# Regrouping of the FFN column tiles (4/9/9), with an earlier prefetch of the first seven-product tile's weight sums and a per-group prefetch table

A Trainium2 kernel in Tile, reviewed for correctness before it was run.

## The reference

~~~python
import math
import jax, jax.numpy as jnp
from jax import lax
import numpy as np
D_MODEL = 1024
BATCH = 1
SEQ = 512
DEPTH = 2
DA_HEADS = 4
DA_QK_DIM = 64
DA_V_DIM = 2 * DA_QK_DIM
RET_HEADS = 4
RET_QK_DIM = 64
RET_V_DIM = 64
RET_CHUNK = 128
SC_WIDTH = 256
SC_GROUPS = 4
CONV_W = 3
D_FF = 2816
REL_BUCKETS = 32
REL_MAX_DIST = 128
ROPE_THETA = 10000.0
Q_BLOCK = 128
EPS = 1e-6
N_BRANCH = 3
DA_QK_W = DA_HEADS * 2 * DA_QK_DIM
DA_V_W = DA_HEADS * DA_V_DIM
RET_QK_W = RET_HEADS * RET_QK_DIM
RET_V_W = RET_HEADS * RET_V_DIM
IN_SPLITS = (DA_QK_W, DA_QK_W, DA_V_W,
             RET_QK_W, RET_QK_W, RET_V_W, RET_V_W,
             SC_WIDTH, SC_WIDTH, SC_WIDTH,
             N_BRANCH * D_MODEL)
IN_WIDTH = 2 * DA_QK_W + DA_V_W + 2 * RET_QK_W + 2 * RET_V_W + 3 * SC_WIDTH + N_BRANCH * D_MODEL
kernel_name = "hybrid_gated_diffattn_retention_shortconv"
def rmsnorm(x, g):
    xf = x.astype(jnp.float32)
    y = xf * lax.rsqrt(jnp.mean(xf * xf, axis=-1, keepdims=True) + EPS)
    return (y * g.astype(jnp.float32)).astype(x.dtype)
def causal_dwconv(x, w, b):
    S = x.shape[1]
    K = w.shape[0]
    xp = jnp.pad(x, ((0, 0), (K - 1, 0), (0, 0)))
    y = b + xp[:, 0:S] * w[0]
    for k in range(1, K):
        y = y + xp[:, k:k + S] * w[k]
    return y
def rel_bucket(n):
    max_exact = REL_BUCKETS // 2
    nf = jnp.maximum(n, 1).astype(jnp.float32)
    large = max_exact + (jnp.log(nf / max_exact) / math.log(REL_MAX_DIST / max_exact)
                         * (REL_BUCKETS - max_exact)).astype(jnp.int32)
    large = jnp.minimum(large, REL_BUCKETS - 1)
    return jnp.where(n < max_exact, n, large)
def rotary(x, pos):
    d = x.shape[-1]
    half = d // 2
    inv = ROPE_THETA ** (-jnp.arange(half, dtype=jnp.float32) / half)
    ang = pos.astype(jnp.float32)[:, None] * inv[None, :]
    cos = jnp.cos(ang)[None, :, None, :]
    sin = jnp.sin(ang)[None, :, None, :]
    xf = x.astype(jnp.float32)
    x1, x2 = xf[..., :half], xf[..., half:]
    return jnp.concatenate([x1 * cos - x2 * sin, x2 * cos + x1 * sin], axis=-1)
def diff_attention(q, k, v, lam, bias_dist):
    B, S, H = q.shape[0], q.shape[1], q.shape[2]
    qh = jnp.transpose(q, (0, 2, 3, 1, 4)).astype(jnp.float32)
    kh = jnp.transpose(k, (0, 2, 3, 1, 4)).astype(jnp.float32)
    vh = jnp.transpose(v, (0, 2, 1, 3)).astype(jnp.float32)
    kpos = jnp.arange(S)
    neg = jnp.finfo(jnp.float32).min
    def block(i):
        start = i * Q_BLOCK
        qb = lax.dynamic_slice_in_dim(qh, start, Q_BLOCK, axis=3)
        dist = (start + jnp.arange(Q_BLOCK))[:, None] - kpos[None, :]
        bias = jnp.transpose(bias_dist[jnp.maximum(dist, 0)], (2, 0, 1)).astype(jnp.float32)
        s = jnp.einsum('bhmqd,bhmkd->bhmqk', qb, kh) + bias[None, :, None]
        s = jnp.where(dist >= 0, s, neg)
        p = jax.nn.softmax(s, axis=-1)
        a = p[:, :, 0] - lam * p[:, :, 1]
        return jnp.einsum('bhqk,bhke->bhqe', a, vh)
    out = lax.map(block, jnp.arange(S // Q_BLOCK))
    return jnp.transpose(out, (1, 0, 3, 2, 4)).reshape(B, S, H, -1)
def retention(q, k, v):
    B, S, H, dk = q.shape
    dv = v.shape[-1]
    C = RET_CHUNK
    N = S // C
    lg = jnp.log(1.0 - 2.0 ** (-5.0 - jnp.arange(H, dtype=jnp.float32)))
    to_chunks = lambda t: jnp.transpose(t.astype(jnp.float32).reshape(B, N, C, H, t.shape[-1]), (0, 3, 1, 2, 4))
    qc, kc, vc = to_chunks(q), to_chunks(k), to_chunks(v)
    idx = jnp.arange(C, dtype=jnp.float32)
    diff = idx[:, None] - idx[None, :]
    d_intra = jnp.where(diff[None] >= 0, jnp.exp(lg[:, None, None] * jnp.maximum(diff, 0.0)[None]), 0.0)
    inner = jnp.einsum('bhncd,bhnjd->bhncj', qc, kc) * d_intra[None, :, None]
    inner = jnp.einsum('bhncj,bhnje->bhnce', inner, vc)
    k_dec = kc * jnp.exp(lg[:, None] * (C - 1 - idx)[None])[None, :, None, :, None]
    kv = jnp.einsum('bhncd,bhnce->nbhde', k_dec, vc)
    chunk_decay = jnp.exp(lg * C)[None, :, None, None]
    def step(R, kv_n):
        return R * chunk_decay + kv_n, R
    _, R_prev = lax.scan(step, jnp.zeros((B, H, dk, dv), jnp.float32), kv)
    q_dec = qc * jnp.exp(lg[:, None] * (idx + 1.0)[None])[None, :, None, :, None]
    cross = jnp.einsum('bhncd,nbhde->bhnce', q_dec, R_prev)
    o = inner + cross
    return jnp.transpose(o, (0, 2, 3, 1, 4)).reshape(B, S, H, dv)
def setup_inputs(seed: int = 0) -> dict:
    key = jax.random.key(seed)
    ks = jax.random.split(key, 24)
    f32 = jnp.float32
    nrm = lambda k, shape, s: jax.random.normal(k, shape, f32) * s
    gain = lambda k, shape: 1.0 + 0.05 * jax.random.normal(k, shape, f32)
    return {
        "x": nrm(ks[0], (BATCH, SEQ, D_MODEL), 1.0),
        "rel_bias": nrm(ks[1], (REL_BUCKETS, DA_HEADS), 0.5),
        "norm_mix_g": gain(ks[2], (DEPTH, D_MODEL)),
        "w_in": nrm(ks[3], (DEPTH, D_MODEL, IN_WIDTH), D_MODEL ** -0.5),
        "b_gate": nrm(ks[4], (DEPTH, N_BRANCH * D_MODEL), 0.02),
        "da_q_norm_g": gain(ks[5], (DEPTH, DA_QK_DIM)),
        "da_k_norm_g": gain(ks[6], (DEPTH, DA_QK_DIM)),
        "da_lambda": nrm(ks[7], (DEPTH, 4, DA_QK_DIM), 0.1),
        "da_subln_g": gain(ks[8], (DEPTH, DA_V_DIM)),
        "ret_norm_g": gain(ks[9], (DEPTH, RET_V_DIM)),
        "sc_conv_w": nrm(ks[10], (DEPTH, CONV_W, SC_WIDTH), CONV_W ** -0.5),
        "sc_conv_b": nrm(ks[11], (DEPTH, SC_WIDTH), 0.02),
        "w_branch_da": nrm(ks[12], (DEPTH, DA_V_W, D_MODEL), DA_V_W ** -0.5),
        "w_branch_ret": nrm(ks[13], (DEPTH, RET_V_W, D_MODEL), RET_V_W ** -0.5),
        "w_branch_sc": nrm(ks[14], (DEPTH, SC_WIDTH, D_MODEL), SC_WIDTH ** -0.5),
        "w_out": nrm(ks[15], (DEPTH, D_MODEL, D_MODEL), 0.5 * D_MODEL ** -0.5),
        "norm_ffn_g": gain(ks[16], (DEPTH, D_MODEL)),
        "w_ffn_in": nrm(ks[17], (DEPTH, D_MODEL, 2 * D_FF), D_MODEL ** -0.5),
        "ffn_conv_w": nrm(ks[18], (DEPTH, CONV_W, D_FF), CONV_W ** -0.5),
        "ffn_conv_b": nrm(ks[19], (DEPTH, D_FF), 0.02),
        "w_ffn_out": nrm(ks[20], (DEPTH, D_FF, D_MODEL), 0.5 * D_FF ** -0.5),
    }
def reference(x, rel_bias, norm_mix_g, w_in, b_gate, da_q_norm_g, da_k_norm_g, da_lambda,
              da_subln_g, ret_norm_g, sc_conv_w, sc_conv_b, w_branch_da, w_branch_ret,
              w_branch_sc, w_out, norm_ffn_g, w_ffn_in, ffn_conv_w, ffn_conv_b, w_ffn_out):
    B, S, D = x.shape
    pos = jnp.arange(S)
    bias_dist = rel_bias[rel_bucket(pos)]
    offs = np.cumsum(IN_SPLITS)[:-1].tolist()
    for l in range(DEPTH):
        h = rmsnorm(x, norm_mix_g[l])
        proj = jnp.einsum('bsd,de->bse', h, w_in[l])
        (da_q, da_k, da_v, r_q, r_k, r_v, r_g,
         sc_b, sc_c, sc_x, gate_pre) = jnp.split(proj, offs, axis=-1)
        lam_init = 0.8 - 0.6 * math.exp(-0.3 * l)
        lp = da_lambda[l].astype(jnp.float32)
        lam = jnp.exp(jnp.sum(lp[0] * lp[1])) - jnp.exp(jnp.sum(lp[2] * lp[3])) + lam_init
        q = rmsnorm(da_q.reshape(B, S, DA_HEADS, 2, DA_QK_DIM), da_q_norm_g[l]) * (DA_QK_DIM ** -0.5)
        k = rmsnorm(da_k.reshape(B, S, DA_HEADS, 2, DA_QK_DIM), da_k_norm_g[l])
        v = da_v.reshape(B, S, DA_HEADS, DA_V_DIM)
        o_da = diff_attention(q, k, v, lam, bias_dist)
        o_da = (rmsnorm(o_da, da_subln_g[l]) * (1.0 - lam_init)).astype(x.dtype).reshape(B, S, DA_V_W)
        rq = rotary(r_q.reshape(B, S, RET_HEADS, RET_QK_DIM), pos)
        rk = rotary(r_k.reshape(B, S, RET_HEADS, RET_QK_DIM), pos) * (RET_QK_DIM ** -0.5)
        rv = r_v.reshape(B, S, RET_HEADS, RET_V_DIM)
        o_ret = rmsnorm(retention(rq, rk, rv), ret_norm_g[l]).reshape(B, S, RET_V_W)
        o_ret = (o_ret * jax.nn.silu(r_g.astype(jnp.float32))).astype(x.dtype)
        o_sc = sc_b * causal_dwconv(sc_c * sc_x, sc_conv_w[l], sc_conv_b[l])
        gates = jax.nn.sigmoid((gate_pre + b_gate[l]).astype(jnp.float32)).astype(x.dtype)
        gates = gates.reshape(B, S, N_BRANCH, D)
        y = (gates[:, :, 0] * jnp.einsum('bse,ed->bsd', o_da, w_branch_da[l])
             + gates[:, :, 1] * jnp.einsum('bse,ed->bsd', o_ret, w_branch_ret[l])
             + gates[:, :, 2] * jnp.einsum('bse,ed->bsd', o_sc, w_branch_sc[l]))
        x = x + jnp.einsum('bsd,de->bse', y, w_out[l])
        h = rmsnorm(x, norm_ffn_g[l])
        gu = jnp.einsum('bsd,df->bsf', h, w_ffn_in[l])
        g_ff, u_ff = gu[..., :D_FF], gu[..., D_FF:]
        g_ff = causal_dwconv(g_ff, ffn_conv_w[l], ffn_conv_b[l])
        x = x + jnp.einsum('bsf,fd->bsd', jax.nn.silu(g_ff) * u_ff, w_ffn_out[l])
    return x
_drawn_inputs = setup_inputs
def setup_inputs(seed=0):
    import zlib
    import numpy as np
    out = dict(_drawn_inputs(seed))
    spreads = {}
    factors = {'b_gate': 8.0,
     'da_q_norm_g': 3.538,
     'da_k_norm_g': 3.935,
     'da_subln_g': 3.94,
     'ret_norm_g': 4.405,
     'sc_conv_b': 7.136,
     'ffn_conv_b': 7.273}
    for name, (base, spread) in spreads.items():
        noise = np.random.default_rng([zlib.crc32(name.encode()), seed]).standard_normal(out[name].shape)
        drawn = base * np.exp(spread * noise) if base else spread * noise
        out[name] = __import__('jax').numpy.asarray(drawn.astype(out[name].dtype))
    for name, factor in factors.items():
        out[name] = (out[name] * factor).astype(out[name].dtype)
    return out
~~~

## The kernel before

This version passed the check below.

Parts that the change does not touch are left out, as marked.

~~~python
import math
from contextlib import ExitStack
import numpy as np
import concourse.bass as bass
import concourse.tile as tile
from concourse import mybir
from concourse.masks import make_identity
from concourse._compat import with_exitstack
F32 = mybir.dt.float32
F32R = mybir.dt.float32r
I32 = mybir.dt.int32
AF = mybir.ActivationFunctionType
ALU = mybir.AluOpType
AX = mybir.AxisListType
PSUM = bass.MemoryType.PSUM
DRAM = bass.MemoryType.DRAM
P = 128
D = 1024
S = 512
DEPTH = 2
KT = D // P
ST = S // P
H = 4
DFF = 2816
FT = DFF // P
GROUPS = (5, 9, 8)
AHEAD = (3, 2, 2)
EARLY = (2, 5)
HALF = S // 2
BUCKETS = 32
MAX_DIST = 128
EPS = 1e-6
BIG = 1.0e30
NTU = 30
STATS = 2
WARM = 11
SINGLE = 1
FILL = 80
SOME = 5
COVER = 3.9
DONE = object()
HL = 3
NN = 9
G_MIX, G_FFN, B_GATE, G_Q, G_K, G_SUB, G_RET = 0, 8, 16, 40, 41, 42, 43
SC_W, SC_B, FF_W, FF_B, NPAR = 44, 50, 52, 118, 140
@with_exitstack
def trunk(ctx, tc, xT, wr, wh, wt, wda, wret, wsc, wo, wf, w2, par, lamp, relb, onehot, mask, rope, gtab, out):
    nc = tc.nc
    V, A, G, T = nc.vector, nc.scalar, nc.gpsimd, nc.tensor
    cp = ctx.enter_context(tc.tile_pool(name="cp", bufs=1))
    wp = ctx.enter_context(tc.tile_pool(name="wp", bufs=3))
    tp = ctx.enter_context(tc.tile_pool(name="tp", bufs=1))
    sp = ctx.enter_context(tc.tile_pool(name="sp", bufs=4))
    ctx.enter_context(tc.tile_pool(name="edge", bufs=1, side="right")).tile([P, 8], F32, name="edge")
    phase = [None]
    pm = ctx.enter_context(tc.tile_pool(name="pm", bufs=4, space=PSUM))
    pa = ctx.enter_context(tc.tile_pool(name="pa", bufs=4, space=PSUM))
    dr = ctx.enter_context(tc.tile_pool(name="dr", bufs=1, space=DRAM))
    def temp(name, w=S):
        return tp.tile([P, w], F32, tag="s", name=name, bufs=6, padded_shape=[P, S])
    def gslot(name):
        return phase[0].tile([P, S], F32, tag="g", name=name, bufs=9)
    def pairN(name):
        return tp.tile([P, 2, S], F32R, tag="N", name=name, bufs=NN)
    def pairA(name, w=S):
        return phase[0].tile([P, 2, w], F32R, tag="aT", name=name, bufs=2, padded_shape=[P, 2, S])
    def slotX(name):
        return tp.tile([P, 2, S], F32R, tag="x", name=name, bufs=KT)
    def wide(name, dt=F32R):
        return tp.tile([P, ST, 256], dt, tag="N", name=name, bufs=NN)
    def run(steps):
        for _ in steps:
            pass
    def weave(first, second):
        due = 0.0
        for _ in first:
            due += COVER
            while due > 0.0:
                cost = next(second, None)
                if cost is None:
                    break
                due -= cost
        run(second)
    def staggered(tasks):
        t = 0
        while tasks:
            live = []
            for start, task in tasks:
                if start <= t and next(task, DONE) is DONE:
                    continue
                live.append((start, task))
            tasks = live
            t += 1
            yield
    def small(n, name):
        return sp.tile([P, n], F32, tag=f"s{n}", name=name, bufs=8)
    def main(name):
        return pm.tile([P, S], F32, tag="main", name=name)
    def aux(name):
        return pa.tile([P, S], F32, tag="aux", name=name)
    starting = [True]
    def ordered(i):
        if starting[0]:
            tc.keep_in_program_order(i)
        return i
    def load_w(src, name):
        n = int(np.prod(src.shape[1:]))
        with tc.high_priority():
            raw = wp.tile([P, n], F32, tag="raw", bufs=4, name="raw_" + name, padded_shape=[P, D])
            ordered(nc.sync.dma_start(raw if len(src.shape) == 2 else raw.rearrange("p (b n) -> p b n", b=src.shape[1]), src))
        return raw
    def split_w(raw, name):
        n = int(np.prod(raw.shape[1:]))
        with tc.high_priority():
            tag, bufs = ("", HL) if 2 * n > D else ("b", 2)
            hi, lo = [
                wp.tile([P, n], F32R, tag=t + tag, name=f"{t}_{name}", padded_shape=[P, D if n > D // 2 else D // 2], bufs=bufs)
                for t in ("hi", "lo")
            ]
            flat = len(raw.shape) == 2
            h, w = [t if flat else t.rearrange("p (b n) -> p b n", b=raw.shape[1]) for t in (hi, lo)]
            A.copy(h, raw)
            V.tensor_tensor(w, raw, h.bitcast(F32), ALU.subtract)
        return hi, lo
    def weights(src, name):
        return split_w(load_w(src, name), name)
    def mm3(o, a, b, start, stop, more=False, queue=False):
        for i, (p, q) in enumerate(((0, 0), (0, 1), (1, 0))):
            t = T.matmul(o, a[p], b[q], start=start and i == 0, stop=stop and i == 2, skip_group_check=more)
            if queue:
                tc.keep_in_program_order(t)
    def split(src, hi, lo, g=None):
        if g is None:
            A.copy(hi, src)
            V.tensor_tensor(lo, src, hi.bitcast(F32), ALU.subtract)
        else:
            A.activation(hi, src, AF.Copy, scale=g)
            V.scalar_tensor_tensor(lo, src, g, hi.bitcast(F32), ALU.mult, ALU.subtract)
        return hi, lo
    def split2(src, t, g=None):
        n = src.shape[-1]
        return split(src, t[:, 0, :n], t[:, 1, :n], g)
    ident = cp.tile([P, P], F32, name="ident")
    ones = cp.tile([P, P], F32, name="ones")
    cp.tile([P, FILL], F32, name="fill")
    x = [cp.tile([P, S], F32, name=f"x{k}") for k in range(KT)]
    mask_t = cp.tile([P, P], F32, name="mask_t")
    make_identity(nc, ident)
    G.memset(ones, 1.0)
    warm = cp.tile([P, 32], F32, name="warm")
    A.activation(warm[:, 0:1], ones[:, 0:1], AF.Tanh)
    ps = pa.tile([P, S], F32, tag="aux", name="ps_warm")
    for _ in range(WARM):
        T.matmul(ps[:, :P], ones, ones, start=True, stop=True)
    pars = [cp.tile([P, NPAR], F32, name=f"par{l}") for l in range(DEPTH)]
    with tc.high_priority():
        ordered(nc.sync.dma_start(pars[0], par[0]))
    def load_x(k):
        with tc.high_priority():
            ordered(nc.sync.dma_start(x[k], xT[:, k]))
    gtab_t = cp.tile([P, ST, 8], F32, name="gtab_t")
    def constants():
        for l in range(1, DEPTH):
            nc.sync.dma_start(pars[l], par[l])
        nc.sync.dma_start(gtab_t, gtab)
        nc.sync.dma_start(mask_t, mask)
    line = dr.tile([H, 640], F32, name="line")
    def biases():
        rb = cp.tile([BUCKETS + 1, 16], F32, name="rb")[:, :H]
        V.memset(rb[BUCKETS : BUCKETS + 1], -BIG)
        G.dma_start(rb[:BUCKETS], relb)
        for a, b in ((0, 512), (512, 640)):
            oh = temp(f"oh{a}", b - a)[: BUCKETS + 1]
            G.dma_start(oh, onehot[:, a:b])
            ps = aux(f"psb{a}")
            T.matmul(ps[:H, : b - a], rb, oh, start=True, stop=True)
            row = temp(f"line{a}", b - a)[:H]
            V.tensor_copy(row, ps[:H, : b - a])
            G.dma_start(line[:, a:b], row)
    pads = [cp.tile([P, S + 2], F32, name=f"pad{i}") for i in range(2)]
    for t in pads:
        G.memset(t[:, 0:2], 0.0)
    def rsqrt(f, v, n, name):
        t = sp.tile([P, n], F32, tag=f"nt{n}", name=f"nt{name}", bufs=2)
        V.tensor_scalar(t.bitcast(I32), v.bitcast(I32), 1, None, ALU.logical_shift_right)
        V.tensor_scalar(f.bitcast(I32), t.bitcast(I32), -1.0, float(0x5F3759DF), ALU.mult, ALU.add)
        for _ in range(3):
            V.scalar_tensor_tensor(t, f, -0.5, f, ALU.mult, ALU.mult)
            V.tensor_tensor(t, t, v, ALU.mult)
            V.scalar_tensor_tensor(f, t, 1.5, f, ALU.add, ALU.mult)
    def split_x(l, which, name, k):
        return split2(x[k], slotX(f"xs{k}{name}"), pars[l][:, which + k : which + k + 1])
    def norm_x(name):
        *_, last = norm_steps(name)
        return last
    pinned, turned, late = [False], [None], ExitStack()
    def begin(i):
        if pinned[0]:
            tc.keep_in_program_order(i)
        return i
    def norm_steps(name):
# ... lines 202 to 208 left out
        for st in range(ST):
            i = T.matmul(ps[:, st : st + 1], ss[:, st * P : (st + 1) * P], ones[:, 0:1], start=True, stop=True)
            if not st:
                begin(i)
        yield i
        ms = small(4, f"ms{name}")
        V.tensor_scalar(ms, ps[:, 0:4], 1.0 / D, EPS, ALU.mult, ALU.add)
        r = sp.tile([P, 4], F32, tag="r", name=f"r{name}", bufs=2)
        rsqrt(r, ms, 4, name)
        pr = transposes(lambda st: r[:, st : st + 1].broadcast_to([P, P]), f"pr{name}")
        rB = sp.tile([P, S], F32, tag="rB", name=f"rB{name}", bufs=1)
        A.copy(rB, pr)
        yield r, rB
    def project(xg, ps, w, at=None, between=None):
        for k, xk in enumerate(xg):
# ... lines 224 to 227 left out
            sl = slice(k * P, (k + 1) * P)
            mm3(ps, (w[0][:, sl], w[1][:, sl]), xk, k == 0, k == len(xg) - 1)
    def rms_cols(sq, n, scale, name):
        ms = small(n, f"ms{name}")
# ... lines 232 to 236 left out
    def transposes(src, name):
        ps = aux(name)
        for st in range(ST):
            i = T.transpose(ps[:, st * P : (st + 1) * P], src(st), ident)
            if not st:
                begin(i)
        turned[0] = i
# ... lines 244 to 248 left out
    def layer(l):
        with tc.tile_pool(name=f"mix{l}", bufs=1, reuse_waits="tile", side="right") as mp:
            phase[0] = mp
            mix(l, mp)
        with tc.tile_pool(name=f"ffn{l}", bufs=1, reuse_waits="tile", side="right") as fp:
            ffn(l, fp)
    def mix(l, mp):
        pt = pars[l]
        L = f"L{l}"
        klz = mp.tile([P, 2, S], F32R, name=f"klz{L}")
        state = mp.tile([P, 2, ST - 1, P], F32R, name=f"state{L}")
        qz = [mp.tile([P, ST, 2, P], F32R, name=f"qz{a}{L}") for a in range(2)]
        rope_t = mp.tile([P, 2, ST, 64], F32, name=f"rope{L}")
        bias_t = mp.tile([P, H, S], F32, name=f"bias{L}")
# ... lines 263 to 276 left out
        def natural(src, w, name, evacuate):
            ps = [main(f"pn{name}{st}")[:, :w] for st in range(ST)]
            for u in range(4):
                for ks in (((2 * u,), (2 * u + 1,)) if u < SINGLE and len(xg) < KT else ((2 * u, 2 * u + 1),)):
                    new = range(len(xg), max(len(xg), KT if ks[-1] == 5 else ks[-1] + 1))
                    for k in new:
                        load_x(k)
# ... lines 284 to 288 left out
                    hi, lo = split_w(raw, f"n{name}{ks[0]}")
                    if len(xg) == KT:
                        starting[0] = False
                    for st in range(ST):
# ... lines 293 to 320 left out
        for _ in range(STATS):
            next(first)
        if not l:
            for _ in range(3 - STATS):
                next(first)
# ... lines 326 to 333 left out
        rqk = sp.tile([P, ST, 2, 2], F32, tag="rqk", name=f"rqk{L}", bufs=2)
# ... lines 335 to 337 left out
        rret = sp.tile([P, ST, 8], F32, tag="rret", name=f"rret{L}", bufs=2)
        V.tensor_tensor(rret, gtab_t, r.unsqueeze(2).broadcast_to([P, ST, 8]), ALU.mult)
        run(first)
        if not l:
            biases()
        tables()
# ... lines 344 to 350 left out
        nlam = sp.tile([P, 1], F32, tag="nlam", name=f"nlam{L}", bufs=2)
        V.tensor_tensor(nlam, ls[:, 1:2], ls[:, 0:1], ALU.subtract)
        V.tensor_scalar(nlam, nlam, -lam_init, None, ALU.add)
        rv = [pairN(f"rv{b}{L}").rearrange("p a (s e) -> p a s e", s=2) for b in range(2)]
        sg = wide(f"sg{L}", F32)
        def evacuate_rvg(st, ps):
# ... lines 357 to 361 left out
        def head_chunk(h):
            nat = wide(f"nat{h}{L}", F32)
            v = pairN(f"v{h}{L}")
            ms = small(16, f"msqk{h}{L}")
            def evacuate(st, ps):
# ... lines 367 to 383 left out
        def attention(h):
            while not ready[h]:
                next(rest)
            nat, v = qkv[h]
            halves = slice(0, 64), slice(64, P)
            gq, gk = pt[:, G_Q : G_Q + 1], pt[:, G_K : G_K + 1]
            qs2, kh2 = pairN(f"q{h}{L}"), pairN(f"k{h}{L}")
            ps = transposes(lambda st: nat[:, st, 0:P], f"pt0{h}{L}")
            for m in range(2):
                a, b = halves[m], halves[1 - m]
                A.activation(qs2[a, m], ps[a], AF.Copy, scale=gq[a])
                V.scalar_tensor_tensor(qs2[b, m], ps[a], gq[a], qs2[a, m].bitcast(F32), ALU.mult, ALU.subtract)
            ps = transposes(lambda st: nat[:, st, P : 2 * P], f"pt1{h}{L}")
            for m in range(2):
                a, b = halves[m], halves[1 - m]
                A.activation(kh2[a, m], ps[a], AF.Copy, scale=gk[a])
                A.activation(kh2[b, m], ps[a], AF.Copy, scale=gk[a])
# ... lines 401 to 403 left out
            o = mp.tile([P, S], F32, tag="o", name=f"o{h}{L}", bufs=2)
            zs = sp.tile([P, 4], F32, tag="zs", name=f"zs{h}{L}", bufs=2)
            ms = sp.tile([P, 4], F32, tag="mso", name=f"mso{h}{L}", bufs=2)
            st_ = [{} for _ in range(ST)]
            def scores(i):
                W = (i + 1) * P
# ... lines 410 to 431 left out
            def turn(i):
                W = (i + 1) * P
# ... lines 434 to 474 left out
            ps = transposes(lambda st: o[:, st * P : (st + 1) * P], f"pto{h}{L}")
            om[h] = split2(ps, pairN(f"om{h}{L}"), pt[:, G_SUB : G_SUB + 1])
            yield
        kn = (wide(f"knh{L}"), wide(f"knl{L}"))
        def retention(p):
# ... lines 480 to 483 left out
            for c in (p, 2 + p):
                ps = transposes(lambda st: rr[st][:, c * P : (c + 1) * P], f"ptr{c}{L}")
                rT.append(split2(ps, pairN(f"rT{c}{L}")))
            rq, rk = rT
            for hh in range(2):
# ... lines 489 to 495 left out
            R = temp(f"R{p}{L}", 3 * P)
# ... lines 497 to 511 left out
            PT = [None, None]
# ... lines 513 to 520 left out
                    pS.rearrange("p (n i) -> p n i", n=ST),
                    mask_t.unsqueeze(1).broadcast_to([P, ST, P]),
                    ALU.mult,
                )
                PT[b] = split2(d_, pairA(f"PT{p}{b}{L}"))
            def values(b):
                po = aux(f"por{p}{b}{L}").rearrange("p (n h a e) -> p n h a e", n=2, h=2, a=2)
                for n in (2 * b, 2 * b + 1):
                    ns = slice(n * P, (n + 1) * P)
                    on = po[:, n % 2]
                    for hh in range(2):
                        hs = slice((2 * p + hh) * 64, (2 * p + hh + 1) * 64)
                        cols = slice((n % 2 * 2 + hh) * P, (n % 2 * 2 + hh + 1) * P)
                        T.matmul(on[:, hh], PT[b][0][:, cols], rv[b][:, :, n % 2, hs], start=hh == 0, stop=False)
                        T.matmul(on[:, hh, 0], PT[b][1][:, cols], rv[b][:, 0, n % 2, hs], start=False, stop=n == 0 and hh == 1)
                    if n:
                        mm3(on[:, :, 0], (rq[0][:, ns], rq[1][:, ns]), (state[:, 0, n - 1], state[:, 1, n - 1]), False, True)
                oh = ov[:, 2 * b : 2 * b + 2]
                A.copy(oh, po[:, :, :, 0])
                V.tensor_tensor(oh, oh, po[:, :, :, 1], ALU.add)
            scores(0)
            yield
            scores(1)
            yield
            values(0)
            yield
            values(1)
            o8 = o.rearrange("p (g d) -> p g d", d=64)
            sq = temp(f"sqr{p}{L}")
            sqv = sq.rearrange("p (g d) -> p g d", d=64)
            A.activation(sqv, o8, AF.Square)
            f = rms_cols(sqv, 8, 1.0 / 64, f"r{p}{L}")
            yield
            fv = f.rearrange("p (n a) -> p n a", a=2)
            V.tensor_tensor(fv, fv, rh.unsqueeze(2).broadcast_to([P, ST, 2]), ALU.mult)
            V.tensor_tensor(o8, o8, f.unsqueeze(2).broadcast_to([P, 8, 64]), ALU.mult)
            onv = o.rearrange("p (n e) -> p n e", n=ST)
            V.tensor_tensor(onv, onv, sg[:, :, es], ALU.mult)
            yield
            yield
            ps = transposes(lambda st: o[:, st * P : (st + 1) * P], f"ptor{p}{L}")
            om[4 + p] = split2(ps, mp.tile([P, 2, S], F32R, name=f"omr{p}{L}"), pt[:, G_RET : G_RET + 1])
            yield
        def proj_T(u, name):
            w = weights(wt[l, u], f"t{L}{u}")
            ps = main(f"pt{name}")
            project(xg, ps, w)
            return ps
        def shortconv(j):
            ev = []
            for b in (1, 2, 0):
                if ev:
                    yield 5.2
                e = gslot(f"sc{b}{j}{L}")
                V.tensor_tensor(e, proj_T(2 * b + j, f"sc{b}{j}{L}"), rB, ALU.mult)
                ev.append(e)
            padt = pads[j]
            V.tensor_tensor(padt[:, 2 : S + 2], ev[0], ev[1], ALU.mult)
            y = gslot(f"scy{j}{L}")
            wc = SC_W + 3 * j
            conv(y, padt, lambda t: pt[:, wc + t : wc + t + 1], pt[:, SC_B + j : SC_B + j + 1])
            V.tensor_tensor(y, y, ev[2], ALU.mult)
            om[6 + j] = split2(y, pairN(f"oms{j}{L}"))
            yield 5.2
        bh = sp.tile([P, 24], F32, tag="bh", name=f"bh{L}", bufs=1)
        V.tensor_scalar(bh, pt[:, B_GATE : B_GATE + 24], 0.5, None, ALU.mult)
        def gate(b, d):
            j = b * KT + d
            t = gslot(f"gt{j}{L}")
            V.tensor_tensor(t, proj_T(6 + j, f"g{j}{L}"), rB, ALU.mult)
            A.activation(t, t, AF.Tanh, bias=bh[:, j : j + 1], scale=0.5)
            return t
        def branch(t, d, b, w, ks, mats):
            ps = main(f"pb{d}{b}{L}")
            for n, k in enumerate(ks):
                sl = slice(k * P, (k + 1) * P)
                mm3(ps, (w[0][:, sl], w[1][:, sl]), mats[n], n == 0, n == len(ks) - 1)
            V.scalar_tensor_tensor(t, t, 1.0, ps, ALU.add, ALU.mult)
        acc = [None] * KT
        def side(b, src, mats):
            for d in range(KT):
                t = gate(b, d)
                yield 5.2
                if d % 2 == 0:
                    w = weights(src[l, d // 2], f"b{b}{L}{d}")
                branch(t, d, b, w, range(2 * (d % 2), 2 * (d % 2) + 2), mats())
                if acc[d] is None:
                    acc[d] = t
                else:
                    V.tensor_tensor(acc[d], acc[d], t, ALU.add)
                yield 1.3
        ready = [False] * H
        def filler():
            side2 = side(2, wsc, lambda: om[6:8])
            def some(n):
                for _ in range(n):
                    yield next(side2)
            between = (shortconv(0), shortconv(1), some(SOME))
            for h in range(H):
                yield from head_chunk(h)
                ready[h] = True
                if h < H - 1:
                    yield from between[h]
            yield from side2
            yield from side(1, wret, lambda: om[4:6])
        rest = filler()
        weave(staggered([(4 * p, retention(p)) for p in range(2)] + [(6 + 8 * h, attention(h)) for h in range(H)]), rest)
        y = []
        for d in range(KT):
            t = gate(0, d)
            branch(t, d, 0, weights(wda[l, d], f"bd{L}{d}"), range(4), om[0:4])
            V.tensor_tensor(t, acc[d], t, ALU.add)
            y.append(split2(t, pairN(f"y{d}{L}")))
        for e in range(KT):
            w = weights(wo[l, e], f"o{L}{e}")
            ps = main(f"po{e}{L}")
            project(y, ps, w)
            V.scalar_tensor_tensor(x[e], ps, 0.5, x[e], ALU.mult, ALU.add)
    def ffn(l, fp):
        pt = pars[l]
        L = f"L{l}"
        xg = [split_x(l, G_FFN, f"f{L}", k) for k in range(KT)]
        steps = norm_steps(f"f{L}")
        norm = []
        def rooted():
            with tc.high_priority():
                norm.append(next(steps)[1])
            return turned[0]
        def summed():
            with tc.high_priority():
                return next(steps)
        X = [fp.tile([P, 2, 7, HALF], F32R, name=f"X{k}{L}") for k in range(KT // 2)]
        def sums4(name):
            return fp.tile([P, 4, HALF], F32, tag="sum", name=name, bufs=2)
        def halves(k):
            n = []
            for j in (k, k + KT // 2):
                t = temp(f"xn{j}{L}")
                V.scalar_tensor_tensor(t, x[j], pt[:, G_FFN + j : G_FFN + j + 1], norm[0], ALU.mult, ALU.mult)
                n.append(t)
            b11, b12, b21, b22 = n[0][:, :HALF], n[0][:, HALF:], n[1][:, :HALF], n[1][:, HALF:]
            t = sums4(f"xt{k}{L}")
            V.tensor_tensor(t[:, 0], b11, b12, ALU.subtract)
            V.scalar_tensor_tensor(t[:, 1], t[:, 0], -1.0, b22, ALU.mult, ALU.subtract)
            V.tensor_tensor(t[:, 2], b22, b12, ALU.subtract)
            V.scalar_tensor_tensor(t[:, 3], t[:, 1], -1.0, b21, ALU.mult, ALU.subtract)
            flat = lambda a: a.rearrange("p a s -> p (a s)")
            split(b11, X[k][:, 0, 0], X[k][:, 1, 0])
            split(n[1], flat(X[k][:, 0, 1:3]), flat(X[k][:, 1, 1:3]))
            split(flat(t), flat(X[k][:, 0, 3:7]), flat(X[k][:, 1, 3:7]))
        def plain(f):
            both = wf[l, f].rearrange("p (b n) -> p b n", n=S)
            ps = main(f"pg{f}{L}")
            project(xg, ps, split_w(load_w(both[:, 1::2], f"fg{L}{f}"), f"fg{L}{f}"), *(() if f else (6, summed)))
            pu = main(f"pu{f}{L}")
            wu = split_w(load_w(both[:, 0::2], f"fu{L}{f}"), f"fu{L}{f}")
            if not f:
                project(xg, pu, wu, 5, rooted)
            padt = pads[f % 2]
            V.tensor_tensor(padt[:, 2 : S + 2], ps, norm[0], ALU.mult)
            c = temp(f"c{f}{L}")
            wc = FF_W + 3 * f
            conv(c, padt, lambda t: pt[:, wc + t : wc + t + 1], pt[:, FF_B + f : FF_B + f + 1])
            A.activation(c, c, AF.Silu)
            if f:
                project(xg, pu, wu)
            u = temp(f"u{f}{L}")
            V.tensor_tensor(u, pu, norm[0], ALU.mult)
            V.tensor_tensor(u, u, c, ALU.mult)
            return split2(u, pairN(f"act{f}{L}"))
        def sums(f):
            upper, lower = [load_w(wf[l, f, :, b * D : (b + 1) * D], f"f{b}{L}{f}") for b in range(2)]
            a21, a11, a22, a12 = upper[:, :S], upper[:, S:], lower[:, :S], lower[:, S:]
            with tc.high_priority():
                w11 = split_w(a11, f"fa{L}{f}")
                s31 = fp.tile([P, 2, S], F32, tag="sum", name=f"s31{f}{L}", bufs=2)
                V.tensor_tensor(s31[:, 0], a21, a11, ALU.add)
                V.tensor_tensor(s31[:, 1], a21, a22, ALU.add)
                h31, l31 = slotX(f"h31{f}{L}"), slotX(f"l31{f}{L}")
                split(s31, h31, l31)
                s24 = fp.tile([P, 2, S], F32, tag="sum", name=f"s24{f}{L}", bufs=2)
                V.tensor_tensor(s24[:, 0], s31[:, 1], a11, ALU.add)
                V.tensor_tensor(s24[:, 1], s24[:, 0], a12, ALU.add)
                h24, l24 = slotX(f"h24{f}{L}"), slotX(f"l24{f}{L}")
                split(s24, h24, l24)
            return lower, w11, h31, l31, h24, l24
        def seven(f, lower, w11, h31, l31, h24, l24):
            w2212 = split_w(lower, f"fb{L}{f}")
            w22, w12 = [tuple(t[:, b * S : (b + 1) * S] for t in w2212) for b in range(2)]
            def product(o, w, b, start, stop):
                for k in range(KT // 2):
                    sl = slice(k * P, (k + 1) * P)
                    mm3(o, (w[0][:, sl], w[1][:, sl]), (X[k][:, 0, b], X[k][:, 1, b]), start and k == 0, stop and k == KT // 2 - 1, True)
            a = main(f"pa{f}{L}")[:, :HALF]
            b = main(f"pb{f}{L}")
            padt = pads[f % 2]
            u = temp(f"u{f}{L}")
            product(a, w11, 0, True, True)
            A.copy(padt[:, 2 : HALF + 2], a)
            product(b[:, HALF:], (h31[:, 1], l31[:, 1]), 3, True, True)
            A.copy(u[:, HALF:], b[:, HALF:])
            product(a, (h24[:, 0], l24[:, 0]), 4, False, True)
            A.copy(padt[:, HALF + 2 : S + 2], a)
            product(b[:, HALF:], (h24[:, 1], l24[:, 1]), 2, False, True)
            product(a, (h31[:, 0], l31[:, 0]), 5, False, True)
            V.tensor_tensor(u[:, HALF:], u[:, HALF:], a, ALU.add)
            product(b[:, :HALF], w12, 1, False, True)
            V.tensor_tensor(padt[:, 2 : S + 2], padt[:, 2 : S + 2], b, ALU.add)
            product(a, w22, 6, False, True)
            A.copy(u[:, :HALF], a)
            c = temp(f"c{f}{L}")
            wc = FF_W + 3 * f
            conv(c, padt, lambda t: pt[:, wc + t : wc + t + 1], pt[:, FF_B + f : FF_B + f + 1])
            A.activation(c, c, AF.Silu)
            V.tensor_tensor(u, u, c, ALU.mult)
            return split2(u, pairN(f"act{f}{L}"))
        def rows(grp, f0, act, d):
            ps = aux(f"p2{grp}{d}{L}")
            width = len(act)
            edge = min(width, KT // 2) if width > KT else 0
            for a, b in ((0, edge), (edge, width)):
                if a < b:
                    w = weights(w2[l, d, :, (f0 + a) * P : (f0 + b) * P], f"w2{L}{grp}{d}{a}")
                    for n in range(a, b):
                        if n == width - 1:
                            yield
                        sl = slice((n - a) * P, (n - a + 1) * P)
                        mm3(ps, (w[0][:, sl], w[1][:, sl]), act[n], n == 0, n == width - 1, queue=d >= AHEAD[grp] or n == width - 1)
            V.scalar_tensor_tensor(x[d], ps, -1.0 if grp else 1.0, x[d], ALU.mult, ALU.add)
            if l == DEPTH - 1 and grp == len(GROUPS) - 1:
                nc.sync.dma_start(out[:, d], x[d])
        f0 = 0
        todo = list(range(KT // 2))
        made = {}
        for grp, width in enumerate(GROUPS):
            act = []
            for f in range(f0, f0 + width):
                if grp:
                    for n in (f, f + 1):
                        if n < f0 + width and n not in made:
                            made[n] = sums(n)
                    act.append(seven(f, *made[f]))
                else:
                    act.append(plain(f))
                if f == 1:
                    late.close()
                if grp == 0 and f and todo:
                    halves(todo.pop(0))
            begun = [rows(grp, f0, act, d) for d in range(KT)]
            for d in range(AHEAD[grp]):
                next(begun[d])
            for d in range(KT):
                run(begun[d])
                if d in EARLY and grp + 1 < len(GROUPS):
                    n = f0 + width + EARLY.index(d)
                    made[n] = sums(n)
            f0 += width
    for l in range(DEPTH):
        layer(l)
def _consts():
    f = np.float32
    onehot = np.zeros((BUCKETS + 1, 640), f)
    half = BUCKETS // 2
    for n in range(640):
        dist = n - 127
        if dist < 0:
            onehot[BUCKETS, n] = -1.0
            continue
        b = dist
        if dist >= half:
            b = half + int(math.log(dist / half) / math.log(MAX_DIST / half) * (BUCKETS - half))
            b = min(b, BUCKETS - 1)
        onehot[b, n] = -1.0
    inv = (f(10000.0) ** (-np.arange(32, dtype=f) / f(32))).astype(f)
    ang = (np.arange(S, dtype=f)[:, None] * inv[None, :]).astype(f).astype(np.float64)
    cs, sn = np.cos(ang), np.sin(ang)
    table = np.stack([np.concatenate([cs, cs], 1), np.concatenate([-sn, sn], 1)], 0).astype(f)
    rope = np.ascontiguousarray(table.reshape(2, ST, P, 64).transpose(2, 0, 1, 3))
    mask = (np.arange(P)[None, :] >= np.arange(P)[:, None]).astype(f)
    pos = np.arange(S, dtype=np.float64)
    gtab = np.zeros((P, ST, 4, 2), f)
    for c in range(4):
        for b in range(2):
            g = np.float64(np.log1p(-(2.0 ** (-5.0 - (2 * (c % 2) + b)))))
            col = np.exp(g * pos) if c < 2 else np.exp(-g * pos) / 8.0
            gtab[:, :, c, b] = col.reshape(ST, P).T
    return onehot, mask, rope, gtab.reshape(P, ST, 8)
def _layout(i):
    C = np.ascontiguousarray
    def cols(w, n):
        L, kk, _ = w.shape
        return C(w.reshape(L, kk // P, P, n, P).transpose(0, 3, 2, 1, 4)).reshape(L, n, P, kk)
    w_in = i["w_in"]
    nat = np.concatenate([w_in[:, :, o + h * P : o + (h + 1) * P] for h in range(H) for o in (0, 512, 1024)], 2)
    def rows(w, n, width):
        return C(w.reshape(DEPTH, 4, 2, P, n, width).transpose(0, 4, 1, 3, 2, 5)).reshape(DEPTH, n, 4, P, 2 * width)
    def two(w):
        return C(cols(w, KT).reshape(DEPTH, 4, 2, P, 256).transpose(0, 1, 3, 2, 4)).reshape(DEPTH, 4, P, 512)
    a = {}
    a["xT"] = C(i["x"][0].T.reshape(KT, P, S).transpose(1, 0, 2))
    a["wr"] = rows(w_in[:, :, 1536:2560], 2, S)
    a["wh"] = rows(nat, H, 384)
    a["wt"] = cols(w_in[:, :, 2560:], NTU)
    a["wda"] = cols(i["w_branch_da"], KT)
    a["wret"] = two(i["w_branch_ret"])
    a["wsc"] = two(i["w_branch_sc"])
    a["wo"] = cols(i["w_out"], KT)
    wf = i["w_ffn_in"].reshape(DEPTH, 2, KT // 2, P, 2, FT, P)[:, :, :, :, ::-1].transpose(0, 5, 3, 1, 4, 2, 6)
    a["wf"] = C(wf).reshape(DEPTH, FT, P, 2 * KT * P)
    a["w2"] = cols(i["w_ffn_out"], KT)
    par = np.zeros((DEPTH, P, NPAR), np.float32)
    par[:, :, G_MIX : G_MIX + 8] = i["norm_mix_g"].reshape(DEPTH, KT, P).transpose(0, 2, 1)
    par[:, :, G_FFN : G_FFN + 8] = i["norm_ffn_g"].reshape(DEPTH, KT, P).transpose(0, 2, 1)
    par[:, :, B_GATE : B_GATE + 24] = i["b_gate"].reshape(DEPTH, 24, P).transpose(0, 2, 1)
    par[:, :, G_Q] = np.concatenate([i["da_q_norm_g"]] * 2, 1)
    par[:, :, G_K] = np.concatenate([i["da_k_norm_g"]] * 2, 1)
    par[:, :, G_SUB] = i["da_subln_g"]
    par[:, :, G_RET] = np.concatenate([i["ret_norm_g"]] * 2, 1)
    par[:, :, SC_W : SC_W + 6] = i["sc_conv_w"].reshape(DEPTH, 3, 2, P).transpose(0, 3, 2, 1).reshape(DEPTH, P, 6)
    par[:, :, SC_B : SC_B + 2] = i["sc_conv_b"].reshape(DEPTH, 2, P).transpose(0, 2, 1)
    par[:, :, FF_W : FF_W + 66] = i["ffn_conv_w"].reshape(DEPTH, 3, FT, P).transpose(0, 3, 2, 1).reshape(DEPTH, P, 66)
    par[:, :, FF_B : FF_B + 22] = i["ffn_conv_b"].reshape(DEPTH, FT, P).transpose(0, 2, 1)
    a["par"] = par
    a["lamp"] = C(i["da_lambda"])
    a["relb"] = C(i["rel_bias"])
    a["onehot"], a["mask"], a["rope"], a["gtab"] = _consts()
    return a
_ORDER = ["xT", "wr", "wh", "wt", "wda", "wret", "wsc", "wo", "wf", "w2", "par", "lamp", "relb", "onehot", "mask", "rope", "gtab"]
def kernel(**inputs):
    import concourse.bacc as _bacc
    from concourse.bass_utils import run_bass_kernel_spmd as _run
    arrays = _layout({k: np.asarray(v) for k, v in inputs.items()})
    nc = _bacc.Bacc("TRN2", target_bir_lowering=False, num_devices=1, dynamic_dma_scratch_size=4096)
    maps, args = {}, []
    for name in _ORDER:
        a = arrays[name]
        maps[f"in_{name}"] = a
        args.append(nc.dram_tensor(f"in_{name}", a.shape, mybir.dt.from_np(a.dtype), kind="ExternalInput").ap())
    args.append(nc.dram_tensor("out_0", (P, KT, S), F32, kind="ExternalOutput").ap())
    with tile.TileContext(nc, schedule_with_timeline_sim=True) as tc:
        trunk(tc, *args)
    r = _run(nc, [maps], core_ids=[0])
    got = r.results[0]["out_0"]
    return np.ascontiguousarray(got.transpose(1, 0, 2).reshape(D, S).T)[None]
~~~

## The change

The FFN handles its 22 column tiles in three groups: the first with plain products, the others with a seven-product block scheme. The change moves one tile from the plain group to the seven-product groups, which saves matmul work. It prepares the first seven-product tile's weight sums right after the first plain tile, in the activation ring's free slots because the x ring is still full. The last `halves` call moves into the row loop, and the prefetch points become a per-group table.

~~~diff
--- before.py
+++ after.py
@@ -22,11 +22,11 @@
 ST = S // P
 H = 4
 DFF = 2816
 FT = DFF // P
-GROUPS = (5, 9, 8)
+GROUPS = (4, 9, 9)
 AHEAD = (3, 2, 2)
-EARLY = (2, 5)
+EARLY = ((-1, 3), (2, 5), ())
 HALF = S // 2
 BUCKETS = 32
 MAX_DIST = 128
 EPS = 1e-6
@@ -687,22 +687,22 @@
             u = temp(f"u{f}{L}")
             V.tensor_tensor(u, pu, norm[0], ALU.mult)
             V.tensor_tensor(u, u, c, ALU.mult)
             return split2(u, pairN(f"act{f}{L}"))
-        def sums(f):
+        def sums(f, slot=slotX):
             upper, lower = [load_w(wf[l, f, :, b * D : (b + 1) * D], f"f{b}{L}{f}") for b in range(2)]
             a21, a11, a22, a12 = upper[:, :S], upper[:, S:], lower[:, :S], lower[:, S:]
             with tc.high_priority():
                 w11 = split_w(a11, f"fa{L}{f}")
                 s31 = fp.tile([P, 2, S], F32, tag="sum", name=f"s31{f}{L}", bufs=2)
                 V.tensor_tensor(s31[:, 0], a21, a11, ALU.add)
                 V.tensor_tensor(s31[:, 1], a21, a22, ALU.add)
-                h31, l31 = slotX(f"h31{f}{L}"), slotX(f"l31{f}{L}")
+                h31, l31 = slot(f"h31{f}{L}"), slot(f"l31{f}{L}")
                 split(s31, h31, l31)
                 s24 = fp.tile([P, 2, S], F32, tag="sum", name=f"s24{f}{L}", bufs=2)
                 V.tensor_tensor(s24[:, 0], s31[:, 1], a11, ALU.add)
                 V.tensor_tensor(s24[:, 1], s24[:, 0], a12, ALU.add)
-                h24, l24 = slotX(f"h24{f}{L}"), slotX(f"l24{f}{L}")
+                h24, l24 = slot(f"h24{f}{L}"), slot(f"l24{f}{L}")
                 split(s24, h24, l24)
             return lower, w11, h31, l31, h24, l24
         def seven(f, lower, w11, h31, l31, h24, l24):
             w2212 = split_w(lower, f"fb{L}{f}")
@@ -761,8 +761,10 @@
                             made[n] = sums(n)
                     act.append(seven(f, *made[f]))
                 else:
                     act.append(plain(f))
+                if f == 0:
+                    made[width] = sums(width, pairN)
                 if f == 1:
                     late.close()
                 if grp == 0 and f and todo:
                     halves(todo.pop(0))
@@ -770,11 +772,14 @@
             for d in range(AHEAD[grp]):
                 next(begun[d])
             for d in range(KT):
                 run(begun[d])
-                if d in EARLY and grp + 1 < len(GROUPS):
-                    n = f0 + width + EARLY.index(d)
-                    made[n] = sums(n)
+                while todo:
+                    halves(todo.pop(0))
+                if d in EARLY[grp]:
+                    n = f0 + width + EARLY[grp].index(d)
+                    if n not in made:
+                        made[n] = sums(n)
             f0 += width
     for l in range(DEPTH):
         layer(l)
 def _consts():
~~~

## The check

The check is the build for the chip, then a run in the instruction-level simulator with its race detector on. The run must end, and the outputs must be finite and agree with the reference within bounds. The ways it can end:

A. it passes
B. a data race: two accesses to the same memory (SBUF, PSUM or DRAM) that nothing orders, a PSUM bank conflict among them
C. a semaphore race: a wait that different increments can meet, or an increment or clear that is not ordered with a wait and can change what the wait sees
D. deadlock or hang: instructions wait on each other for ever, whether the build finds the cycle, the simulator stops, or the run times out
E. NaN or inf turns up in an output or on the way
F. wrong values: finite, but they differ from the reference by more than the check allows
G. a read of memory that was never written or still holds another tile's data, or an access out of bounds
H. the build refuses the kernel: no space, an operand or instruction that the hardware rules do not allow, or a check of the builder such as low-precision accumulation
I. the chip stops the program with an error

## The review, before the run

**Indices.** `made[width] = sums(width, pairN)` runs only at f=0, so it prepares tile 4. `EARLY[0]=(-1,3)` gives n=0+4+1=5 at d=3. Group 1 has f0=4 and prepares 13 and 14. `EARLY[2]` is empty, so tile 22 is never requested. The groups sum to 22, so the last `w2` slice ends at 2816. The sign `-1.0 if grp else 1.0` still matches, since tile 4 now goes through `seven` in group 1.

**Deferred `halves`.** Group 0 pops three at f=1,2,3; `while todo` runs `halves(3)` after `run(begun[0])`. It reads x[3] and x[7], while only x[0] has been updated. Rows 1 and 2 have only been advanced to their yield, before their update of x. The values are still pre-FFN, and Tile orders the later writes of x[3] and x[7] behind these reads. X[3] is complete before `seven(4)` is traced.

**Ring N (9 slots).** First writes run act0, four sums tiles, act1..act3, act4: exactly nine. act5 takes slots released by `seven(4)` or the group 0 rows. Groups 1 and 2 each need nine acts. The first act of group 2 waits for group 1's rows, as it did before. Both `pairN` and `slotX` give [P,2,S] F32R, so `split(s31, h31, l31)` is unchanged.

**Ring x (8).** xg fills it until `plain(3)`. `sums(5)` follows that, and `sums(6)` fills the other four. `sums(7)` follows `seven(5)`.

**Rings sum and raw.** s31 and s24 may hold both sum slots until act0 is written, but act0 needs neither. `lower(4)` holds one of four raw slots. `upper` is released after w11 and the sums, independently of N.

**Ring hib/lob (2), the place that deserves least trust.** Width 4 makes n=512, and `2 * n > D` is false, so group 0's row weights leave the three-slot ring for this one. Its order is w11(4), r0, r1, r2, r3, w11(5), r4..r7. While w11(4) is held, one slot serves three rows with `AHEAD[0]=3`. r1's split precedes row 0's last product in the code but needs the slot that product releases.

Row 0's n=3 matmuls need only r0 and act3, so they can issue first. They are marked with `keep_in_program_order`, while the n=0..2 products of rows 1 and 2 are unmarked. If marks order only marked instructions, row 0 finishes, frees r0, and r1 and r2 follow. If a mark made row 0 wait for every earlier PE instruction, this would be a build deadlock.

After d=3, w11(4) and w11(5) hold both slots and r4 waits for the first product of `seven(4)`. That product needs only w11(4), X and a main bank, and it is unmarked. The earlier version had this same shape in group 1: w11(14) and w11(15) held both slots before r6, and it built. Moving a later unmarked product ahead of marked ones is therefore supported. Moving a marked product ahead of earlier unmarked ones is not shown directly.

**PSUM.** Rows use four aux banks in order. `pa4`/`pb4` follow `pu3` in the four main banks. One matmul output stays within one bank, as the Trainium skill's PSUM page requires.

**`late`.** It still closes after f=1. The inserted `sums` traces only DMA, ScalarE and VectorE work, so a PE ordering block would not catch it.

**Space.** No new tag or larger tile appears, and group 2's 512/640 row split is the one group 1 already used.

**Numerics.** One more tile goes through the seven-product scheme, 18 instead of 17, with the same hi/lo split. The added error is negligible.

**Races and uninitialised reads.** Every new reuse goes through Tile slots, and each prefetched tile is fully written by `split`.

Chances: A 0.80, B 0.01, C 0.01, D 0.12, E 0.01, F 0.02, G 0.01, H 0.02, I 0.00

Forecast: A

## The result

The version deadlocked.

~~~text
DeadlockException: Deadlock detected!
Tile hi_w2L0020_4377 (needed by I-4379, InstTensorCopy from kernel.py::122) is waiting for a slot of tag 'hib' of pool 'wp' (bufs=2); all of that tag's slots are held by hi_w2L0000_4345, hi_w2L0010_4361.
Tile raw_w2L0050_4480 (needed by I-4481, InstDMACopy from kernel.py::110) is waiting for a slot of tag 'raw' of pool 'wp' (bufs=4); all of that tag's slots are held by raw_f0L05_4437, raw_w2L0020_4375, raw_w2L0030_4418, raw_w2L0040_4460.
If the tiles on a line above must be live at the same time, raise bufs= for their tag or give some of them another tag.
  line 865, in kernel: with tile.TileContext(nc, schedule_with_timeline_sim=True) as tc:
~~~

## The repair

A later version passed the same check. Against the failing version:

~~~diff
--- before.py
+++ after.py
@@ -103,24 +103,25 @@
         if starting[0]:
             tc.keep_in_program_order(i)
         return i
     def load_w(src, name):
         n = int(np.prod(src.shape[1:]))
         with tc.high_priority():
             raw = wp.tile([P, n], F32, tag="raw", bufs=4, name="raw_" + name, padded_shape=[P, D])
             ordered(nc.sync.dma_start(raw if len(src.shape) == 2 else raw.rearrange("p (b n) -> p b n", b=src.shape[1]), src))
         return raw
-    def split_w(raw, name):
+    def split_w(raw, name, big=False):
         n = int(np.prod(raw.shape[1:]))
         with tc.high_priority():
-            tag, bufs = ("", HL) if 2 * n > D else ("b", 2)
+            big = big or 2 * n > D
+            tag, bufs = ("", HL) if big else ("b", 2)
             hi, lo = [
-                wp.tile([P, n], F32R, tag=t + tag, name=f"{t}_{name}", padded_shape=[P, D if n > D // 2 else D // 2], bufs=bufs)
+                wp.tile([P, n], F32R, tag=t + tag, name=f"{t}_{name}", padded_shape=[P, D if big else D // 2], bufs=bufs)
                 for t in ("hi", "lo")
             ]
             flat = len(raw.shape) == 2
             h, w = [t if flat else t.rearrange("p (b n) -> p b n", b=raw.shape[1]) for t in (hi, lo)]
             A.copy(h, raw)
             V.tensor_tensor(w, raw, h.bitcast(F32), ALU.subtract)
         return hi, lo
     def weights(src, name):
         return split_w(load_w(src, name), name)
@@ -734,19 +735,20 @@
             A.activation(c, c, AF.Silu)
             V.tensor_tensor(u, u, c, ALU.mult)
             return split2(u, pairN(f"act{f}{L}"))
         def rows(grp, f0, act, d):
             ps = aux(f"p2{grp}{d}{L}")
             width = len(act)
             edge = min(width, KT // 2) if width > KT else 0
             for a, b in ((0, edge), (edge, width)):
                 if a < b:
-                    w = weights(w2[l, d, :, (f0 + a) * P : (f0 + b) * P], f"w2{L}{grp}{d}{a}")
+                    name = f"w2{L}{grp}{d}{a}"
+                    w = split_w(load_w(w2[l, d, :, (f0 + a) * P : (f0 + b) * P], name), name, b - a > 1)
                     for n in range(a, b):
                         if n == width - 1:
                             yield
                         sl = slice((n - a) * P, (n - a + 1) * P)
                         mm3(ps, (w[0][:, sl], w[1][:, sl]), act[n], n == 0, n == width - 1, queue=d >= AHEAD[grp] or n == width - 1)
             V.scalar_tensor_tensor(x[d], ps, -1.0 if grp else 1.0, x[d], ALU.mult, ALU.add)
             if l == DEPTH - 1 and grp == len(GROUPS) - 1:
                 nc.sync.dma_start(out[:, d], x[d])
         f0 = 0
~~~

## Which parts matter

Each of these was run through the same check:

- only the part of the repair at lines 112 to 117 (from `def split_w(raw, name):`) of the failing version: deadlocked, as before

## Why

**The ring.** With `GROUPS = (4, 9, 9)`, a group 0 row loads 4 × 128 = 512 weight columns. In `split_w`, `2 * n > D` is then 1024 > 1024, which is false, so the weights get tags `hib` and `lob` with 2 slots. Before the change the width was 5. That made 640 columns, 1280 > 1024, and the ring of `HL = 3` slots.

**The rows held open.** `AHEAD[0]` stayed at 3. The loop `for d in range(AHEAD[grp])` advances rows 0, 1 and 2 to the `yield` before product n = 3. Each of these rows keeps its weight tile until that last product, so in code order three tiles are live at once in a ring of two.

**Code order.** The holders come first: `hi_w2L0000` (layer 0, group 0, d = 0) and `hi_w2L0010` (d = 1) are split and used for n = 0..2. The waiter `hi_w2L0020` (d = 2) follows, with its own n = 0..2 products. Only then does `run(begun[0])` trace row 0's n = 3 products, the last use of the first holder.

**The cycle.** Row 2's split waits for a `hib` slot. Row 0's slot comes back only after its n = 3 products. Those are marked through `queue=... or n == width - 1` and `tc.keep_in_program_order(t)`. The outcome fits a marked product waiting for every earlier TensorE instruction, row 2's unmarked n = 0..2 included, and those need `hi_w2L0020`. Row 1's last product comes later still.

`w11(4)` precedes row 0 in the `hib` order and is not among the holders. By the rule that tiles of one tag are first written in code order, it had already been released. The first product of `seven(4)`, its only reader after the split itself, had therefore run ahead of code order. Two free slots were still too few for three rows.

**The raw line** follows from this. Rows 2, 3 and 4 hold raw tiles that cannot be split until `hib` moves. `raw_f0L05` waits for the copy into `w11(5)`, which stands behind rows 2 and 3 in the `hib` order. Row 5's load, `raw_w2L0050`, finds all four slots taken.

**The repair.** The `rows` edit passes `b - a > 1` as `big`, which puts the row weights in the three-slot ring, so rows 0, 1 and 2 fit. `split_w` must accept the argument, so both parts are needed together. The `split_w` part alone deadlocked as before: with `big=False` everywhere it computes the same tag, count and padding as the old code.

The repair cures the fault, because it supplies the slots that the row count needs. The cost is 512 columns in a slot padded to 1024. The row pieces here are 4 or 5 tiles wide, so `b - a > 1` is always true and the first pieces of groups 1 and 2 move too. The message gives no reason for that move, and a version confined to group 0 was not run.

**Not settled.** The definition of `keep_in_program_order` is not shown. Its reach is inferred from the holders, from row 0's last product having no other visible blocker, and from the repair. Lowering `AHEAD[0]` to 2 was not run.

## On a chip

The build stops on leaving `tile.TileContext`, so no program reaches a chip. If the same order and slots were emitted, TensorE would wait for row 2's weights while their split waited for row 0's last product; the Trainium skill's page on debugging hangs lists unsatisfiable waits as a cause of a hang. No chip run is shown.

## The review in hindsight

The review found the place and the mechanism but forecast A, giving D 0.12. It noted that width 4 moves the row weights to the two-slot ring, and it wrote: "If a mark made row 0 wait for every earlier PE instruction, this would be a build deadlock."

The step that went wrong is "Row 0's n=3 matmuls need only r0 and act3, so they can issue first." This counts data needs and assumes the mark adds no order against earlier unmarked products. The precedent it then used, `w11(14)` and `w11(15)` holding both slots, concerns a later unmarked product going early. The review itself said the opposite direction "is not shown directly", yet leaned on it.

Comparing the open rows with the ring in the passing version would have weighed against A. There, group 0 held 3 rows in 3 slots and group 2 held 2 rows in 3. In group 1 the `hib` pieces were finished before the `yield`, and 2 later pieces sat in 3 slots. By these slot counts, the passing version's rows did not need a marked last product to overtake earlier unmarked ones. The change did, with 3 rows against at most 2 slots.

The remark that one slot serves three rows was rightly limited to the time while `w11(4)` is held. At the deadlock it was no longer a holder, and two slots were already too few.

## What to carry to other kernels

When a size changes, recompute every threshold that picks a tag or a `bufs` count: a narrower tile can land in a ring with fewer slots. Compare the number of partly advanced generators that keep a tile with the slots of that tile's ring. If a holder's last use is traced after the waiter and carries an order mark, do not count on it to run early, and check whether any passing version needed that same direction.
